# A change to a kernel

A Trainium2 kernel in Tile. Each change is traced through the code before it is run; then its result is given, and at the end why.

## The inputs

From the reference program:

~~~python
D_MODEL = 1024
BATCH = 1
SEQ = 512
DEPTH = 2
N_MIXERS = 2
MIX_WIDTH = D_MODEL
X_WIDTH = D_MODEL // 4
N_X_HEADS = 4
X_HEAD_DIM = X_WIDTH // N_X_HEADS
SEQ_MIX_WIDTH = MIX_WIDTH - X_WIDTH
LIN_HEAD_DIM = 128
N_LIN_HEADS = SEQ_MIX_WIDTH // LIN_HEAD_DIM
CONV_WIDTH = 4
CHUNK = 64
SB_HEAD_DIM = 64
N_SB_HEADS = SEQ_MIX_WIDTH // SB_HEAD_DIM
SB_BLOCK = 128
N_MEM = 256
D_FF = 4 * D_MODEL
EPS = 1e-6
N_A_LAYERS = (DEPTH + 1) // 2
N_B_LAYERS = DEPTH // 2
IN_A = 4 * SEQ_MIX_WIDTH + 2 * N_LIN_HEADS + X_WIDTH
IN_B = 3 * SEQ_MIX_WIDTH + X_WIDTH
DEPTH_2 = 1
MEM_LEN = 256
POOL_WIDTH = D_MODEL // 2
POOL_WINDOWS = (2, 4, 8, 16)
POOL_GROUPS = len(POOL_WINDOWS)
POOL_GROUP_WIDTH = POOL_WIDTH // POOL_GROUPS
DIFF_HEADS = 4
DIFF_HEAD_DIM = 64
DIFF_V_DIM = 2 * DIFF_HEAD_DIM
Q_WIDTH = DIFF_HEADS * 2 * DIFF_HEAD_DIM
ATTN_WIDTH = DIFF_HEADS * DIFF_V_DIM
MIX_WIDTH_2 = POOL_WIDTH + ATTN_WIDTH
Q_BLOCK = 128
ROPE_THETA = 10000.0
CROSS_HEADS = 4
NORM_EPS = 1e-6
def setup_inputs(seed=0):
    out = dict(first_inputs(seed))
    for name, value in second_inputs(seed + 1).items():
        if name != "x":
            out[name + "_2"] = value
    return out
def setup_inputs(seed=0):
    import zlib
    import numpy as np
    out = dict(_drawn_inputs(seed))
    spreads = {}
    factors = {'mem_norm': 3.485,
     'dt_bias_a': 8.0,
     'g_mix_2': 8.0,
     'pool_scale_2': 8.0,
     'lambda_q1_2': 8.0,
     'lambda_k1_2': 8.0,
     'lambda_q2_2': 4.113,
     'lambda_k2_2': 8.0,
     'g_subln_2': 34.511,
     'g_cross_2': 8.0,
     'g_mem_2': 8.0,
     'g_mlp_2': 16.411,
     'g_final_2': 8.03}
    for name, (base, spread) in spreads.items():
        noise = np.random.default_rng([zlib.crc32(name.encode()), seed]).standard_normal(out[name].shape)
        drawn = base * np.exp(spread * noise) if base else spread * noise
        out[name] = jnp.asarray(drawn.astype(out[name].dtype))
    for name, factor in factors.items():
        out[name] = (out[name] * factor).astype(out[name].dtype)
    return out
~~~

## The kernel

This version passes the check below. Parts that the changes do not touch are left out, as marked.

~~~python
import itertools
import math
from contextlib import ExitStack, contextmanager
import numpy as np
import concourse.bacc as bacc
import concourse.bass as bass
import concourse.tile as tile
from concourse import bass_utils, mybir
F32 = mybir.dt.float32
F32R = mybir.dt.float32r
BF16 = mybir.dt.bfloat16
AF = mybir.ActivationFunctionType
# ... lines 13 to 15 left out
T, D, FF, M, W, P = 512, 1024, 4096, 256, 768, 128
NT = T // P
EPS = 1e-6
LIN_H, SB_H, X_H, DIFF_H = 6, 12, 4, 4
# ... lines 20 to 22 left out
TB = 3
# ... lines 24 to 37 left out
def constants():
# ... lines 39 to 42 left out
    out["ntri"] = -(i[:, None] >= i[None, :]).astype(f)
    lev = []
    for level in range(LEV0, 7):
        b = 1 << level
        s, c = i[:, None], i[None, :]
        lev.append(((s // (2 * b) == c // (2 * b)) & ((c // b) % 2 == 1) & ((s // b) % 2 == 0)).astype(f))
# ... lines 49 to 64 left out
def arrange(a):
    f = {k: np.asarray(v) for k, v in a.items()}
# ... lines 67 to 83 left out
    for b in range(SB_H // 2):
# ... lines 85 to 113 left out
    return {k: np.ascontiguousarray(v) for k, v in o.items()}
LAG_Z=2
LAG_L=8
LAG_A=8
LAG_M=4
SPACE=1
LAG_T=2
# ... lines 121 to 140 left out
SB_ABS=(0,)
ZB=4
SBBANKS=dict(ps="A", tp="ps", z="BC", o="D", fa="E", late="BC")
AB=3
# ... lines 145 to 156 left out
class Net:
    def __init__(self, ctx, tc, I, out):
        self.tc, self.nc, self.I, self.out, self.ctx = tc, tc.nc, I, out, ctx
        nc = self.nc
        pool = lambda n, **k: ctx.enter_context(tc.tile_pool(name=n, bufs=1, **k))
        self.cp, self.wp, self.hp = pool("const"), pool("weights"), pool("acts")
# ... lines 163 to 170 left out
        self.clock, self.stamps, self.lag = 0.0, {}, (LAG_M, LAG_M, 1.5)
# ... lines 172 to 206 left out
    def psum(self, **uses):
        self.uses = {use: itertools.cycle(tags) for use, tags in uses.items() if tags.isupper()}
        self.uses.update({use: self.uses[other] for use, other in uses.items() if not other.isupper()})
    def bank(self, use, shape=(P, 512)):
        tag = next(self.uses[use])
        return self.ps.tile(list(shape), F32, name=use, tag=tag, bufs=1 if tag in "DE" else 2)
# ... lines 213 to 215 left out
    def wchunk(self, ap, into=None):
        n = ap.shape[-1]
        s = self.wp.tile([P, D], F32, name="ws", tag="ws", bufs=3)
        self.nc.sync.dma_start(s[:, :n], ap)
        if into is None:
            h = self.wp.tile([P, D], F32R, name="wh", tag="wh", bufs=WB)
# ... lines 222 to 225 left out
        for c in range(0, n, step):
            c = slice(c, c + step)
# ... lines 228 to 230 left out
    def mm(self, out, lhs, rhs, start, stop, more=False):
        self.clock += math.prod(rhs.shape[1:]) * (1 if rhs.dtype == F32R else 4) / 2400
        return self.nc.tensor.matmul(out, lhs, rhs, start=start, stop=stop or more, skip_group_check=more)
# ... lines 234 to 236 left out
    def weave(self, chains, work):
        value = lambda t: t() if callable(t) else t
        self.clock = work_at = 0.0
        at = {c: next(c) for c in chains}
        while at or work:
            due = [c for c, t in at.items() if value(t) <= self.clock]
            if due:
                at[due[0]] = next(due[0], None)
                if at[due[0]] is None:
                    del at[due[0]]
# ... lines 247 to 250 left out
            else:
                self.clock = min(map(value, [*at.values(), work_at]))
# ... lines 253 to 258 left out
    def stamped(self, key, delay):
        return lambda: self.stamps.get(key, math.inf) + delay
    def mm3(self, out, lhs, rhs, start, stop):
        mm = self.mm
        mm(out, lhs[0], rhs[0], start=start, stop=False)
        mm(out, lhs[0], rhs[1], start=False, stop=False)
        return mm(out, lhs[1], rhs[0], start=False, stop=stop)
# ... lines 266 to 271 left out
    def square_sum(self, np_, src, acc, junk=None):
        if junk is None:
            junk = np_.tile([P, 512], BF16, name="junk", tag="junk")
        self.nc.scalar.activation(junk, src, AF.Square, scale=1 / 32.0, accum_out=acc)
    def rstd(self, np_, ss):
        nc = self.nc
        v = np_.tile([P, 1], F32, name="v", tag="v", bufs=4)
        nc.vector.scalar_tensor_tensor(out=v, in0=ss[:, 0:1], scalar=EPS, in1=ss[:, 1:2], op0=ALU.add, op1=ALU.add)
# ... lines 280 to 283 left out
    def norming(self, np_, src, g, hi, lo, t, bank="tp", keep=True, junk=None):
# ... lines 285 to 292 left out
        for j, y in enumerate(ys):
            nc.vector.scalar_tensor_tensor(out=y, in0=src[j], scalar=r, in1=g[j], op0=ALU.mult, op1=ALU.mult)
        yield self.clock + LAG_Y
        for j, y in enumerate(ys):
            tp = self.bank(bank, (P, 4, P))
            for k in range(4):
                i = self.turn(tp[:, k, :], y[:, k * P:(k + 1) * P])
                self.late.setdefault(t, []).append(i)
            c = slice(t * P, (t + 1) * P)
# ... lines 302 to 309 left out
    def htiles(self):
        return self.quad(self.hp, "h", 4)
    def xhalves(self, t):
        return [self.x[t][:, j * 512:(j + 1) * 512] for j in range(2)]
    def prenorm(self, np_, gname, tiles, bank="tp", kept=False):
# ... lines 315 to 318 left out
    def hblk(self, h, k, cols=slice(None)):
# ... lines 320 to 323 left out
    def projecting(self, wname, blocks, h, done, ahead=0, n=T, banks=("ps",),
                   between=None, release=None):
        todo = list(blocks)
        groups = ([todo[:ahead]] if ahead else []) + [[b] for b in todo[ahead:]]
        if release:
            groups[-2:] = [todo[-2:]]
        for i, group in enumerate(groups):
# ... lines 331 to 334 left out
            runs = [(r, j, ks) for r in (slice(0, n // 2), slice(n // 2, n)) for j in range(len(group))] if split else [
                (slice(0, n), j, ks) for j in range(len(group))]
            if release and len(group) == 2:
                ks = [*range(4, 8), *range(4)] if release > 0 else ks
                runs = [(slice(0, n), j, part) for part in (ks[:4], ks[4:]) for j in range(2)]
            for r, j, part in runs:
                w, p = wc[j], pp[j]
                for k in part:
                    c = slice(k * P, (k + 1) * P)
# ... lines 344 to 346 left out
                if split and r.start == 0:
                    for t, at in ((2, min(1, ahead - 1)), (3, min(ahead, LT3) - 1)):
                        if j == at:
# ... lines 350 to 352 left out
            for b, p in zip(group, pp):
# ... lines 354 to 357 left out
    def out_gemming(self, wd, lhs, n, kt, done, tiles=range(NT), lead=0, corder=None, tag="acc", into=None,
                    hold=None):
        order = list(corder or range(wd.shape[0]))
        wc = {c: self.wchunk(wd[c], into(j) if into else None) for j, c in enumerate(order)}
        acc = {t: self.bank(tag)[:, :n] for t in tiles} if lead else {}
        def go(t, c):
            for k in range(kt):
                s = slice(k * n, (k + 1) * n)
                last = self.mm3(acc[t], lhs(c * kt + k, t), (wc[c][0][:, s], wc[c][1][:, s]), c == order[0] and k == 0,
                                c == order[-1] and k == kt - 1)
                if hold and (order.index(c) - lead) * kt + k == hold:
# ... lines 369 to 389 left out
    def add_normed(self, np_, t, yg, ss, old=None):
        r = self.rstd(np_, ss)
        for j in range(2):
            x, c = self.xhalves(t)[j], slice(j * 512, (j + 1) * 512)
            self.nc.vector.scalar_tensor_tensor(out=x, in0=yg[:, c], scalar=r, in1=x if old is None else old[:, c],
                                                op0=ALU.mult, op1=ALU.add)
    def mix_out(self, tp, wname, mixed, gname, corder, after, lead=3, store=True):
# ... lines 397 to 400 left out
        for nh in range(2):
            def done(t, p):
                c = slice(nh * 512, (nh + 1) * 512)
                if g is None:
                    nc.vector.tensor_tensor(out=self.x[t][:, c], in0=p, in1=self.x[t][:, c], op=ALU.add)
# ... lines 406 to 415 left out
            self.out_gemm(self.I[wname][nh], lambda k, t: self.hblk(mixed, k, slice(t * P, (t + 1) * P)), 512, 2, done,
# ... lines 417 to 423 left out
    SCHEME = (("b11", "a11", "x", (0, 0, 1)), ("b21", "a12", "y", (0, 0, 1)), ("t1", "s1", "z", (1, 1, -1)),
# ... lines 425 to 430 left out
    def operand_tiles(self, tp):
        tiles = [self.hp.tile([P, 4, T], F32R, name="h", tag="h", bufs=4) for _ in range(4)]
# ... lines 433 to 450 left out
    def wclass(self, tp, wq, name, held):
        tile_, src = self.CLASS[name]
        out = []
        for half in range(2):
# ... lines 455 to 458 left out
            else:
                s = held[tile_, half]
                self.nc.gpsimd.dma_start(s, wq[half, src], accum_op=ALU.add)
            h = self.wp.tile([P, D], F32R, name="wh", tag="wh", bufs=WB)
            l = self.wp.tile([P, D], F32R, name="wl", tag="wl", bufs=WB)
            self.split(h, l, s)
            out.append((h, l))
        return out
    def quarter(self, tp, wq, ops, read):
        held, banks = {}, {}
        ahead = [self.wclass(tp, wq, self.SCHEME[0][0], held)]
        for n, (name, operand, bank, what) in enumerate(self.SCHEME):
            if n + 1 < len(self.SCHEME):
                ahead.append(self.wclass(tp, wq, self.SCHEME[n + 1][0], held))
            w = ahead.pop(0)
            g, s = divmod(self.OPERANDS.index(operand), 2)
            places = [(half, p) for half in range(2) for p in range(2)] if n == 0 else [
                (half, p) for p in range(2) for half in range(2)]
            for half, p in places:
# ... lines 478 to 480 left out
                first = n == [x[2] for x in self.SCHEME].index(bank)
                for j in range(2):
                    m, c = half * 2 + j, slice(j * 512, (j + 1) * 512)
                    t = slice(p * P, (p + 1) * P)
                    lhs = tuple(o[g][:, s, m, t] for o in ops)
                    last = None
                    for x, y in ((0, 0), (0, 1), (1, 0)):
                        last = self.mm(acc, lhs[x], w[half][y][:, c], first and m + x + y == 0, m == 3 and x == 1, True)
                if half:
                    read(p, acc, *what, n, last)
    def mlp(self, tp, i, h, post, after):
# ... lines 492 to 503 left out
        final = {(th, ch): n for n, (_, _, _, (th, ch, _)) in enumerate(self.SCHEME)}
        for f in range(4):
            ops = self.operand_tiles(tp)
            pair = {}
            def relu2(b, p):
                b -= f * 8
                if b % 2 == 0:
                    pair[0] = tp.tile([P, 8, T // 2], F32, name="relu", tag="relu", bufs=1)
                r = pair[0][:, 0::7, :] if b % 2 == 0 else pair[0][:, 1::5, :]
# ... lines 513 to 515 left out
                if b % 2:
                    self.combine(pair[0], ops, b // 2)
            self.project(f"wu{i}", range(f * 8, f * 8 + 8), h, relu2, 0 if f else 5)
            def read(p, acc, th, ch, sign, n, last, f=f):
                t = p + 2 * th
                c = slice(ch * 512, (ch + 1) * 512)
                op = ALU.add if sign > 0 else ALU.subtract
# ... lines 523 to 528 left out
                if f == 0 and n == [x[3][:2] for x in self.SCHEME].index((th, ch)):
                    nc.scalar.activation(y[t][:, c], acc, AF.Copy, scale=float(sign))
# ... lines 531 to 560 left out
    def mem_norming(self, loaded, np_, bank):
        g, m, hi, lo = loaded
        for t in range(2):
            yield from self.norming(np_, m[t], g, hi, lo, t, bank, False)
    def mem_norm(self, pool, np_, src, gname, bank="tp"):
# ... lines 566 to 570 left out
    def mem_kving(self, layer, mh, kdone, vdone):
        yield from self.projecting(f"wmk{layer}", range(2), mh, kdone, n=M)
        yield from self.out_gemming(self.I[f"wmv{layer}"][0], lambda kb, t: self.hblk(mh, kb, slice(t * P, (t + 1) * P)),
# ... lines 574 to 579 left out
    def softmax_rows(self, pool, np_, s, n, scale):
# ... lines 581 to 584 left out
        nc.vector.tensor_scalar(m, m, -scale, None, op0=ALU.mult)
        p = self.half(np_).rearrange("p (j n) -> p j n", j=j)
        z = pool.tile([P, j], F32, name="z", tag="z", bufs=4)
        for q in range(j):
            nc.scalar.activation(p[:, q, :], s[:, q, :], AF.Exp, bias=m[:, q:q + 1], scale=scale,
# ... lines 590 to 601 left out
    def attending(self, pool, np_, scores, scale, tag):
# ... lines 603 to 605 left out
        for half in range(2):
            s = self.bank(tag, (P, 2, M))
            for j in range(2):
                scores(s[:, j, :], slice((half * 2 + j) * P, (half * 2 + j + 1) * P))
            ps.append(self.softmax_rows(pool, np_, s, M, scale))
# ... lines 611 to 623 left out
    def mem_heading(self, pool, np_, h, q, k, v, mix, tag):
        r, b = slice((h % 2) * 64, (h % 2) * 64 + 64), h // 2
        def scores(s, c):
            self.mm3(s, (q[0][r, b, c], q[1][r, b, c]), (k[0][r, b, :], k[1][r, b, :]), True, True)
        pt = yield from self.attending(pool, np_, scores, 0.125, tag)
        yield self.clock + 1.5
        self.stacked_av(lambda: self.half(np_), [(v[j][:, h], *pt[j], 0) for j in range(2)], mix[6 + b], r, tag)
    def stacked_av(self, scratch, terms, dst, r, tag):
# ... lines 632 to 634 left out
        for j, (v, ph, pl, t0) in enumerate(terms):
            vv = v.rearrange("p a d -> p (a d)")
            self.mm(o[:, t0:], vv, pl, start=j == 0, stop=False)
            self.mm(o[:, t0:], vv, ph, start=False, stop=j == n - 1)
        tmp = scratch()
        nc.scalar.activation(tmp[r, :], o[64:128, :], AF.Copy)
        nc.vector.tensor_tensor(out=dst[r, :], in0=o[0:64, :], in1=tmp[r, :], op=ALU.add)
# ... lines 642 to 644 left out
    def layer0(self, h, fp, dp, rest):
        st = {}
        def first(b, p):
            if b == 0:
                st["ba"] = self.half(fp)
                self.nc.scalar.activation(st["ba"], p, AF.Copy)
            else:
                done0(b, p)
        heads = [self.delta_head(dp, hd) for hd in range(LIN_H)]
        done0 = heads[0]["take"]
        self.project("wia", range(4), h, first, 4, banks=("ps",), between=rest.norms)
        mix = rest.mix()
        self.delta_setup(dp, st["ba"])
# ... lines 658 to 666 left out
        def take(b, p):
            hd = (b - 1) // 3
            heads[hd]["take"](b, p)
            if b % 3 == 0:
                self.stamps["in", hd] = self.clock
        scanned, gated = set(), set()
        def gate(b, p):
# ... lines 674 to 681 left out
            gated.add(b)
        def work():
            for o in ORDER0.split():
                n = [int(c) for c in o[1:]]
                if o[0] == "h":
                    if n[0] > 1:
                        yield self.stamped(("prepared", n[0] - 2), 0)
                    yield from self.projecting("wia", range(1 + 3 * n[0], 4 + 3 * n[0]), h, take)
                elif o[0] == "m":
                    yield self.stamped("mh", 2)
                    for j in n:
                        yield from self.mem_kving(j, mh, *((keep(0), keep(1)) if j else (kd, vd)))
                elif o[0] == "q":
                    memq.extend(self.mem_q(fp))
                    yield from self.projecting("wia", (19, 20), h, lambda b, p: memq[1](b - 19, p))
                    self.stamps["mq"] = self.clock
                else:
                    yield from self.projecting("wia", [21 + c for c in n], h, gate, release=1 if n[-1] == 5 else None)
        def prepare():
            for hd in range(LIN_H):
                yield self.stamped(("in", hd), LAG_I)
                yield from self.delta_prepare(dp, hd, heads[hd])
                self.stamps["prepared", hd] = self.clock
        def invert():
            for hd in range(LIN_H):
                yield self.stamped(("prepared", hd), LAG_U)
                yield from self.delta_inverse(dp, heads[hd])
                self.stamps["inverse", hd] = self.clock
        def scan():
            for hd in range(LIN_H):
                yield self.stamped(("inverse", hd), LAG_C)
                yield from self.delta_scan(dp, hd, heads[hd], mix[hd], gated)
                scanned.add(hd)
                self.stamps["scanned", hd] = self.clock
        def memory():
            yield from self.mem_norming(mload, fp, "fa")
            self.stamps["mh"] = self.clock
            for hd in range(X_H):
                yield self.stamped("mq", 2)
                yield from self.mem_heading(fp, fp, hd, memq[0], k, v, mix, "fa")
        mload = self.mem_load(fp, fp, "mem", "g_mem")
        mh = mload[2:]
        self.stamps = {("in", 0): 0.0}
        self.weave([scan(), invert(), prepare(), memory()], work())
        return self.split_mixed(mix, (6, 7, 0, 1, 2, 3, 4, 5))
    def sigmoid(self, t, y):
        nc = self.nc
        nc.scalar.activation(t, y, AF.Exp, scale=-1.0)
        nc.scalar.activation(t, t, AF.Ln, bias=1.0)
        nc.scalar.activation(t, t, AF.Exp, scale=-1.0)
    def delta_setup(self, dp, ba):
# ... lines 733 to 740 left out
        al = dp.tile([P, LIN_H], F32, name="al")
        nc.sync.dma_start(al, self.I["alog"].partition_broadcast(P))
        db = dp.tile([P, LIN_H], F32, name="db")
        nc.sync.dma_start(db, self.I["dtb"].partition_broadcast(P))
        nc.scalar.activation(al, al, AF.Exp)
# ... lines 746 to 752 left out
        nc.scalar.activation(beta, tp[:, :, 0:LIN_H], AF.Exp, scale=-1.0)
        nc.vector.tensor_scalar(beta, beta, 1.0, None, op0=ALU.add)
        nc.vector.reciprocal(beta, beta)
        a, e = new("a"), new("e")
        nc.vector.tensor_tensor(out=a, in0=tp[:, :, LIN_H:2 * LIN_H], in1=bc(db), op=ALU.add)
        nc.scalar.activation(e, a, AF.Abs)
        nc.scalar.activation(e, e, AF.Exp, scale=-1.0)
        nc.scalar.activation(e, e, AF.Ln, bias=1.0)
        nc.vector.scalar_tensor_tensor(out=a, in0=a, scalar=0.0, in1=e, op0=ALU.max, op1=ALU.add)
        g = new("gdec")
        nc.vector.scalar_tensor_tensor(out=g, in0=a, scalar=-1.0, in1=bc(al), op0=ALU.mult, op1=ALU.mult)
        cs = self.bank("acc")
        f = lambda t: t.rearrange("p c h -> p (c h)")
        self.mm(cs[:, 0:24], self.tri, f(g), start=True, stop=True)
        self.mm(cs[:, 32:56], self.ones, f(g), start=True, stop=True)
        gc, egc, ekd, elast = new("gc"), new("egc"), e, a
        nc.vector.tensor_copy(f(gc), cs[:, 0:24])
        nc.scalar.activation(f(egc), f(gc), AF.Exp)
        nc.scalar.activation(f(elast), cs[:, 32:56], AF.Exp)
        nc.vector.tensor_tensor(out=f(ekd), in0=cs[:, 32:56], in1=f(gc), op=ALU.subtract)
        nc.scalar.activation(f(ekd), f(ekd), AF.Exp)
        self.d = dict(beta=beta, gc=gc, egc=egc, ekd=ekd, elast=elast)
    def inv_norm(self, t, scale, use="o", eps=None):
        nc = self.nc
        s = self.bank(use)
        self.mm(s, self.ones, t, start=True, stop=True)
        nc.scalar.activation(t, s, AF.Ln, scale=scale, bias=eps or self.eps)
        nc.scalar.activation(t, t, AF.Exp, scale=-0.5)
    def delta_head(self, dp, hd):
# ... lines 782 to 785 left out
        def take(b, p):
# ... lines 787 to 790 left out
            nc.scalar.activation(o, p, AF.Copy, scale=w[:, 3:4])
            for s in (1, 2, 3):
                nc.vector.scalar_tensor_tensor(out=o[:, s:], in0=p[:, :T - s], scalar=w[:, 3 - s:4 - s],
                                               in1=o[:, s:], op0=ALU.mult, op1=ALU.add)
# ... lines 795 to 799 left out
    def delta_prepare(self, dp, hd, st):
        nc, d = self.nc, self.d
        q, k, v = (st[j] for j in range(3))
        mm = self.mm
# ... lines 804 to 818 left out
        nc.scalar.activation(du, du, AF.Exp)
        eg = v3(tmp())
        nc.scalar.activation(eg, gb, AF.Exp)
# ... lines 822 to 828 left out
        nc.scalar.activation(ss, ss, AF.Ln, bias=self.eps)
        nc.scalar.activation(rk, ss, AF.Exp, scale=0.5)
        nc.scalar.activation(ss, ss, AF.Exp, scale=-1.0)
# ... lines 832 to 839 left out
        if hd > 1:
            yield self.stamped(("scanned", hd - 2), 0)
        G = self.bank("acc", s3)
        for c in t4:
            mm(G[:, c, :], k[:, c, :], k[:, c, :], start=True, stop=True)
# ... lines 845 to 852 left out
        for c in t4:
            nc.scalar.activation(vs[:, c, :], vt[:, c, :], AF.Copy, scale=rk[:, c:c + 1])
        Q = self.bank("acc", s3)
        for c in t4:
            mm(Q[:, c, :], k[:, c, :], q[:, c, :], start=True, stop=True)
# ... lines 858 to 864 left out
        nc.vector.tensor_reduce(out=m, in_=cm.rearrange("p c (b j) -> p c j b", j=NEAR), axis=AX.X, op=ALU.add)
        flat = lambda t: t.rearrange("p c j -> p (c j)")
        nc.vector.tensor_copy(u, self.eye.unsqueeze(1).broadcast_to([P, NT, NEAR]))
        nc.vector.tensor_tensor(out=u[:, :, NEAR - 1:], in0=u[:, :, NEAR - 1:], in1=m[:, :, NEAR - 1:], op=ALU.add)
        for j in range(NEAR - 2, 0, -1):
# ... lines 870 to 872 left out
            nc.vector.tensor_tensor(out=u[:, :, j:], in0=u[:, :, j:], in1=row[:, :, j:], op=ALU.add)
        U = big("U", 2)
# ... lines 875 to 879 left out
        st.update(q=q, q2=q2, k=k, intra=intra, nt=nt, kd=kd, vs=vs, U=U, br=br, nbr=nbr)
    def delta_inverse(self, dp, st):
        nc, mm, s3, t4, nt, U = self.nc, self.mm, [P, NT, P], range(NT), st["nt"], st["U"]
# ... lines 883 to 888 left out
        for lev in range(7 - LEV0):
# ... lines 890 to 895 left out
            n, m = (slice(0, P // 2), slice(P // 2, P)) if last else (slice(0, P), slice(0, P))
            ap = self.bank("inv", s3)[m, :, n]
            for c in t4:
                mm(ap[:, c, :], cm[n, c, m], X[n, c, n], start=True, stop=True)
# ... lines 900 to 902 left out
            if not last:
                z = self.bank("inv", s3)
                for c in t4:
                    mm(half(z, 0)[:, c], U[:, c, :], half(A, 0)[:, c], start=True, stop=True)
# ... lines 907 to 913 left out
        for c in t4:
            mm(half(zt, 1)[n, c], A[:, c, :], half(U, 1)[m, c], start=True, stop=True)
        nc.vector.tensor_tensor(out=half(U, 1)[n], in0=half(U, 1)[n], in1=half(zt, 1)[n], op=ALU.subtract)
        yield self.clock + LAG_C
    def delta_scan(self, dp, hd, st, dst, gated):
        nc, mm, s3, t4, d = self.nc, self.mm, [P, NT, P], range(NT), self.d
        q, k, intra, kd, vs, U, br, nbr = (st[n] for n in ("q", "k", "intra", "kd", "vs", "U", "br", "nbr"))
        op = self.bank("scan", s3)
        S = None
        for c in t4:
            v = vs[:, c, :]
            if S is not None:
                vp = self.bank("scan")[:, :P]
                mm(vp, k[:, c, :], S, start=True, stop=True)
                nc.vector.scalar_tensor_tensor(out=v, in0=vp, scalar=d["egc"][:, c, hd:hd + 1], in1=v, op0=ALU.mult,
                                               op1=ALU.subtract)
                mm(op[:, c, :], S, q[:, c, :], start=True, stop=False)
                yield self.clock + LAG_D
            vp = self.bank("scan")[:, :P]
            mm(vp, U[:, c, :], v, start=True, stop=True)
            vn = dp.tile([P, P], F32, name="vn", tag="vn", bufs=2)
            nc.scalar.activation(vn, vp, AF.Copy, scale=(br if S is None else nbr)[:, c:c + 1])
            yield self.clock + LAG_D
            mm(op[:, c, :], vn, intra[:, c, :], start=S is None, stop=True)
            if c < NT - 1:
                sp = self.bank("scan")[:, :P]
                mm(sp, kd[:, c, :], vn, start=True, stop=True)
                S2 = dp.tile([P, P], F32, name="S", tag="S", bufs=2)
                if S is None:
                    nc.vector.tensor_copy(S2, sp)
                else:
                    nc.vector.scalar_tensor_tensor(out=S2, in0=S, scalar=d["elast"][:, c, hd:hd + 1], in1=sp,
                                                   op0=ALU.mult, op1=ALU.add)
                S = S2
                yield self.clock + LAG_D
        of = op.rearrange("p c d -> p (c d)")
        rn = dp.tile([P, T], F32, name="t", tag="t", bufs=TB0)
        nc.scalar.activation(rn, of, AF.Square)
        nc.vector.scalar_tensor_tensor(out=rn, in0=st["q2"], scalar=P * P * EPS, in1=rn, op0=ALU.mult, op1=ALU.add)
        yield self.clock + LAG_S0
        self.inv_norm(rn, 1 / 128.0, "scan", self.qeps)
        gated = hd in gated
        out = rn if gated else dst
        nc.vector.scalar_tensor_tensor(out=out, in0=of, scalar=self.onorm, in1=rn, op0=ALU.mult, op1=ALU.mult)
        if gated:
            nc.vector.tensor_tensor(out=dst, in0=dst, in1=rn, op=ALU.mult)
    def layer1(self, h, fp, hp, rest):
        nc = self.nc
        ntri = self.const("ntri", hp, True)
        nones = self.filled(hp, [P, P], -1.0, "nones", F32R)
        pairs = [[] for _ in range(6)]
        def take(b, p):
            a = hp.tile([P, T], F32R, name="qkh", tag="qkh", bufs=4)
            l = hp.tile([P, T], F32R, name="qkl", tag="qkl", bufs=4)
            if b % 2:
                nc.scalar.activation(a, p, AF.Copy, scale=0.125)
                nc.vector.scalar_tensor_tensor(out=l, in0=p, scalar=0.125, in1=a.bitcast(F32),
                                               op0=ALU.mult, op1=ALU.subtract)
            else:
                self.split(a, l, p)
            pairs[b // 2].append((a, l))
            if len(pairs[b // 2]) == 2:
                self.stamps["pair", b // 2] = self.clock
        v = {}
        def values(g):
            def done(t, p):
                v[t, g] = hp.tile([P, 4, 2, 64], F32R, name="sv", tag="sv", bufs=8)
                self.split(v[t, g][:, :, 0, :], v[t, g][:, :, 1, :], p.rearrange("p (h d) -> p h d", h=4))
                self.stamps["v", g] = self.clock
            yield from self.out_gemming(self.I["wibv"][g], lambda k, t: self.hblk(h, k, slice(t * P, (t + 1) * P)),
                                        256, 4, done, tag="ps")
        self.project("wib", range(4), h, take, 4, banks=("ps", "ps", "late", "late"), between=rest.norms)
        mix = rest.mix()
        k, vv, kd, vd = self.mem_kv_tiles(fp)
        q, qd = self.mem_q(fp)
        if self.kv_next is None:
            self.mem_kv(1, self.mem_norm(fp, fp, "mem", "g_mem", "fa"), kd, vd)
        else:
            for j, f in ((0, kd), (1, vd)):
                kv = self.half(fp)
                self.nc.sync.dma_start(kv, self.kv_next[:, j].rearrange("p a m -> p (a m)"))
                for b in range(2):
                    f(b, kv[:, b * M:(b + 1) * M])
        def memq(b, p):
            qd(b - 12, p)
            self.stamps["mq"] = self.clock
        def work():
            for o in ORDER.split():
                if o == "mq":
                    yield from self.projecting("wib", (12, 13), h, memq)
                elif o[0] == "v":
                    yield from values(int(o[1]))
                else:
                    b = int(o[1])
# ... lines 1008 to 1024 stand in the diff
                yield self.stamped(("tails", hd), LAG_A)
                self.sb_out(hp, hd, st[hd], [v[t, hd // 4][:, hd % 4] for t in range(NT)], mix[hd // 2])
        def memory():
            for hd in range(X_H):
                yield self.stamped("mq", 2)
                yield from self.mem_heading(fp, fp, hd, q, k, vv, mix, "fa")
        self.stamps = {("pair", 0): 0.0, ("pair", 1): 0.0}
        self.weave([outs(), tails(), scores(), memory()], work())
        return self.split_mixed(mix)
    SB_PLACE = {0: (0, 0), 1: (1, 0), 3: (1, 384), 2: (2, 0)}
    SB_USED = [512, 512, 256]
    def sb_tile(self, hp, use, i, dt, bufs):
        n = self.SB_USED[i]
        b = bufs[1] if i == 2 else bufs[0]
        return hp.tile([P, n], dt, name=f"{use}{n}", tag=f"{use}{n}", bufs=b)
    def sb_views(self, banks):
        return {j: banks[i][:, o:o + T - j * P] for j, (i, o) in self.SB_PLACE.items()}
    def sb_split(self, hp, i, t, use, bufs):
        H, L = (self.sb_tile(hp, use + x, i, F32R, bufs) for x in "hl")
        for j, (bi, o) in self.SB_PLACE.items():
            if bi == i:
# ... lines 1046 to 1104 stand in the diff
                        [(v[j], st["ah"][j], st["al"][j], j * P) for j in range(4)], dst, r, "o")
    def strictly_before(self, t):
        self.nc.gpsimd.affine_select(out=t, in_=t, pattern=[[1, P]], compare_op=ALU.is_gt, fill=0.0, base=0,
                                     channel_multiplier=-1)
    def mixer2(self, h, bp, rest):
        nc = self.nc
        self.ones = self.filled(bp, [P, P], 1.0, "ones")
        qk, v = {}, {}
        cos, sin, swap = self.const("cos", bp), self.const("sin", bp), self.const("swap", bp, True)
        tmp = lambda: bp.tile([P, T], F32, name="w", tag="w", bufs=4)
        rotary = {}
        def rope(b, p):
            raw = bp.tile([P, T], F32R, name="rh", tag="rh", bufs=2)
            rl = bp.tile([P, T], F32R, name="rl", tag="rl", bufs=2)
            self.split(raw, rl, p)
            t1 = tmp()
            nc.vector.tensor_tensor(out=t1, in0=p, in1=cos, op=ALU.mult)
            rotary[b] = raw, rl, t1
            self.stamps["raw", b] = self.clock
        def rotate(b):
            raw, rl, t1 = rotary[b]
            sw = self.bank("sw")
            self.mm(sw, swap, rl, start=True, stop=False)
            self.mm(sw, swap, raw, start=False, stop=True)
            t2 = tmp()
            nc.vector.tensor_tensor(out=t2, in0=sw, in1=sin, op=ALU.mult)
            nc.vector.tensor_tensor(out=t1, in0=t1, in1=t2, op=ALU.add)
            a = bp.tile([P, T], F32R, name="qh", tag="qh", bufs=4)
            l = bp.tile([P, T], F32R, name="ql", tag="ql", bufs=4)
            self.split(a, l, t1)
            qk[b] = (a, l)
            self.stamps["qk", b] = self.clock
        def first(b, p):
            rope(b, p)
            rotate(b)
        self.project("wi2", [4, 8, 5, 9], h, first, 4, banks=("ps", "ps", "s", "s"), between=rest.norms)
        mix = rest.mix()
        self.diff_setup(bp)
        self.pool_setup(bp)
        for t in range(NT):
            v[t] = [bp.tile([P, 512], F32R, name="dv", tag="dv", bufs=8) for _ in range(2)]
        def values(g):
            c = slice(g * 256, (g + 1) * 256)
            def done(t, p):
                self.split(v[t][0][:, c], v[t][1][:, c], p)
                self.stamps["v", g] = self.clock
            yield from self.out_gemming(self.I["wi2v"][g], lambda k, t: self.hblk(h, k, slice(t * P, (t + 1) * P)),
                                        256, 4, done, tag="ps")
        pooled = {}
        def pool(b, p):
            pooled[b] = self.pool_group(bp, b, p, tmp)
            self.stamps["pool", b] = self.clock
        def gate(b, p):
            t = bp.tile([P, T], F32, name="gt", tag="gt", bufs=4)
            self.sigmoid(t, p)
            gates[b - 12] = t
            close(b - 12)
        gates, ready = {}, set()
        def close(k):
            if k in gates and k in ready:
                nc.vector.tensor_tensor(out=mix[k], in0=mix[k], in1=gates[k], op=ALU.mult)
        def work():
            for o in ORDER2.split():
                if o[0] == "v":
                    yield from values(int(o[1]))
                else:
                    done = {"u": pool, "q": rope, "k": rope, "g": gate}[o[0]]
                    b = [{"u": 0, "q": 4, "k": 8, "g": 12}[o[0]] + int(j) for j in o[1:]]
                    yield from self.projecting("wi2", b, h, done, release=-1 if b[-1] == 19 else None)
        def ropes():
            for b in (6, 10, 7, 11):
                yield self.stamped(("raw", b), LAG_R)
                rotate(b)
        def pools():
            for b in range(4):
                yield self.stamped(("pool", b), LAG_P)
                o = self.bank("o")
                c = slice(b * P, (b + 1) * P)
                self.mm3(o, (self.wpl[0][:, c], self.wpl[1][:, c]), pooled[b], True, True)
                nc.scalar.activation(mix[b], o, AF.Copy, scale=self.pscale[:, b:b + 1])
                ready.add(b)
                close(b)
        soft, at = {}, {}
        def scores():
            for hd in range(DIFF_H):
                yield self.stamped(("qk", 4 + hd), LAG_Q)
                yield self.stamped(("qk", 8 + hd), LAG_Q)
                for b in range(NT):
                    soft[hd, b] = self.diff_scores(bp, b, qk[4 + hd], qk[8 + hd], tmp)
                    self.stamps["soft", hd, b] = self.clock
                    yield self.clock + LAG_S
        def turns():
            for hd in range(DIFF_H):
                yield self.stamped(("out", hd - 1), 0) if hd else 0
                at[hd] = [bp.tile([P, 4, T], F32R, name="at", tag="at", bufs=3) for _ in range(2)]
                for b in range(NT):
                    yield self.stamped(("soft", hd, b), LAG_X)
# ... lines 1202 to 1205 left out
                    tq = slice(b * P, n)
                    self.split(at[hd][0][:, :b + 1, tq], at[hd][1][:, :b + 1, tq],
                               av[:, :n].rearrange("p (j q) -> p j q", j=b + 1))
                self.stamps["at", hd] = self.clock
        def outs():
            for hd in range(DIFF_H):
                yield self.stamped(("v", hd // 2), LAG_V)
                yield self.stamped(("at", hd), LAG_V)
                o = self.bank("o")
                e = slice(hd * P, (hd + 1) * P)
                for j in range(NT):
                    self.mm3(o[:, j * P:], (v[j][0][:, e], v[j][1][:, e]),
                             (at[hd][0][:, j, j * P:], at[hd][1][:, j, j * P:]), j == 0, j == NT - 1)
                self.stamps["out", hd] = self.clock
# ... lines 1220 to 1225 left out
                ready.add(4 + hd)
                close(4 + hd)
        self.stamps = {("qk", b): 0.0 for b in (4, 5, 8, 9)}
        self.weave([outs(), turns(), scores(), ropes(), pools()], work())
        return self.split_mixed(mix)
    def diff_setup(self, bp):
# ... lines 1232 to 1234 left out
        pr = bp.tile([P, 2, 64], F32, name="lpr")
        l4 = lm.rearrange("p (a b d) -> p a b d", a=2, b=2)
        nc.vector.tensor_tensor(out=pr, in0=l4[:, :, 0, :], in1=l4[:, :, 1, :], op=ALU.mult)
        s = bp.tile([P, 2], F32, name="ls")
        nc.vector.tensor_reduce(out=s, in_=pr, axis=AX.X, op=ALU.add)
        nc.scalar.activation(s, s, AF.Exp)
        self.lam = bp.tile([P, 1], F32, name="lamv")
        nc.vector.tensor_tensor(out=self.lam, in0=s[:, 0:1], in1=s[:, 1:2], op=ALU.subtract)
        nc.vector.tensor_scalar(self.lam, self.lam, LAM_INIT, None, op0=ALU.add)
# ... lines 1244 to 1249 left out
    def diff_scores(self, bp, b, q, k, tmp):
        nc = self.nc
        n = (b + 1) * P
        tq = slice(b * P, (b + 1) * P)
        ps, zs, ss = [], [], [self.bank("s")[:, :n] for _ in range(2)]
        for i, j in ((0, 0), (0, 1), (1, 0)):
            for c, s in enumerate(ss):
                r = slice(c * 64, c * 64 + 64)
                self.mm(s, q[i][r, tq], k[j][r, :n], start=i + j == 0, stop=False)
        for s in ss:
            self.mm(s[:, b * P:], self.ident_r, self.causal_r, start=False, stop=True)
        for s in ss:
# ... lines 1262 to 1266 left out
            nc.scalar.activation(p, s, AF.Exp, bias=m, scale=0.125, accum_out=z)
            nc.vector.reciprocal(z, z)
            ps.append(p)
            zs.append(z)
        nc.vector.tensor_tensor(out=zs[1], in0=zs[1], in1=self.lam, op=ALU.mult)
        nc.vector.tensor_scalar(ps[1], ps[1], zs[1], None, op0=ALU.mult)
        nc.vector.scalar_tensor_tensor(out=ps[0], in0=ps[0], scalar=zs[0], in1=ps[1], op0=ALU.mult, op1=ALU.subtract)
# ... lines 1274 to 1279 left out
    def pool_group(self, bp, g, p, tmp):
# ... lines 1281 to 1285 left out
        while sh < w:
            nx = tmp()
            nc.vector.tensor_copy(nx[:, :sh], cur[:, :sh])
            nc.vector.tensor_tensor(out=nx[:, sh:], in0=cur[:, sh:], in1=cur[:, :T - sh], op=ALU.add)
# ... lines 1290 to 1299 left out
    def cross2(self, xp, mixed):
# ... lines 1301 to 1311 left out
        for hd in range(X_H):
            if hd % 2 == 0:
                def vdone(t, p):
                    c = slice(hd * 256, hd * 256 + 512)
                    self.split(v[t][0][:, c], v[t][1][:, c], p)
                self.out_gemm(self.I["wcv"][hd // 2], lambda kb, t: self.hblk(mh, kb, slice(t * P, (t + 1) * P)), 512,
# ... lines 1318 to 1320 left out
            def scores(s, c):
# ... lines 1322 to 1324 left out
            pt = self.attend(xp, xp, scores, 1 / 16.0, "acc")
            for b in range(2):
                kb = 2 * hd + b
                o = self.bank("acc")
                for j in range(2):
                    e = slice(kb * P, (kb + 1) * P)
# ... lines 1331 to 1333 left out
class Rest:
    def __init__(self, net, pool, h, kept):
        self.net, self.pool, self.h, self.kept = net, pool, h, kept
    def norms(self):
# ... lines 1338 to 1341 left out
        with net.sooner(OFF_N):
            for d, x in zip(self.kept or (), net.x):
# ... lines 1344 to 1351 left out
def build(tc, I, out, stages="012"):
    with ExitStack() as ctx:
# ... lines 1354 to 1363 left out
        net.psum(tp="ABCDE")
# ... lines 1365 to 1370 left out
        for i in range(2):
            if str(i) not in stages:
                continue
# ... lines 1374 to 1380 left out
            with net.pool(f"tail{i}") as tp:
# ... lines 1382 to 1407 left out
        with net.pool("tail2") as tp:
# ... lines 1409 to 1412 left out
            def final(t):
# ... lines 1414 to 1417 left out
                for j in range(2):
                    c = slice(j * 512, (j + 1) * 512)
# ... lines 1420 to 1425 left out
def kernel(**inputs):
    arrays = arrange(inputs)
    nc = bacc.Bacc("TRN2", target_bir_lowering=False, num_devices=1)
    aps = {k: nc.dram_tensor(k + "_dram", v.shape, F32, kind="ExternalInput").ap() for k, v in arrays.items()}
# ... lines 1430 to 1432 left out
    r = bass_utils.run_bass_kernel_spmd(nc, [{k + "_dram": v for k, v in arrays.items()}], core_ids=[0])
    return np.asarray(r.results[0]["out_0_dram"]).reshape(1, T, D)
~~~

## The check

Each version is built for the chip and then run in the instruction-level simulator with its race detector on. The run must end, and the outputs must be finite and agree with the reference within bounds. A version can fail by a data race, a semaphore race, a deadlock, NaN or inf, wrong values, a read of memory that it has not written, or a refusal by the build. The simulator fills memory that was never written with NaN and refuses most reads of bytes that still belong to an earlier tile. Tile gives a tile its slot at its first write; tiles of one tag take their slots in the order in which the code first writes them, while other ready work may be reordered; a deadlock over slots is found when the kernel is built.

## Change 1, to the kernel above

~~~diff
--- before.py
+++ after.py
@@ -1008,17 +1008,19 @@
                     yield from self.projecting("wib", (2 * b, 2 * b + 1), h, take)
         st, self.zbank = [{} for _ in range(SB_H)], {}
         def scores():
-            for hd in range(SB_H):
-                yield self.stamped(("pair", hd // 2), 2.5)
-                if hd:
-                    yield self.stamped(("scores", hd - 1), SPACE)
-                yield from self.sb_scores(hp, hd, *pairs[hd // 2], st[hd])
-                self.stamps["scores", hd] = self.clock
+            for pr in range(SB_H // 2):
+                yield self.stamped(("pair", pr), 2.5)
+                if pr:
+                    yield self.stamped(("tails", 2 * pr - 2), SPACE)
+                yield from self.sb_scores(hp, pr, *pairs[pr], st)
         def tails():
-            for hd in range(SB_H):
-                yield self.stamped(("scores", hd), LAG_L)
-                yield from self.sb_tails(hp, hd, st[hd], ntri, nones)
-                self.stamps["tails", hd] = self.clock
+            for pr in range(SB_H // 2):
+                for i, needs in ((1, 2), (2, 2), (0, 0)):
+                    for hd in (2 * pr, 2 * pr + 1):
+                        yield self.stamped(("scores", hd, needs), LAG_L)
+                        self.sb_tails(hp, hd, i, st[hd], ntri, nones)
+                        if i == 0:
+                            self.stamps["tails", hd] = self.clock
         def outs():
             for hd in range(SB_H):
                 yield self.stamped(("v", hd // 4), 1.5)
@@ -1046,59 +1048,65 @@
                 self.strictly_before(t[:, o:o + P])
         self.split(H, L, t)
         return H, L
-    def sb_scores(self, hp, hd, k, q, st):
-        nc = self.nc
-        r = slice((hd % 2) * 64, (hd % 2) * 64 + 64)
-        zs, lh, ll = {}, {}, {}
+    def sb_scores(self, hp, pr, k, q, st):
+        nc = self.nc
+        heads = (2 * pr, 2 * pr + 1)
+        for hd in heads:
+            st[hd].update(zs={}, lh={}, ll={})
         for n, i in enumerate((1, 2, 0)):
             if i == 0:
                 yield self.clock + LAG_Z
-            yield self.stamped(("z", 3 * hd + n - ZB), 0) if 3 * hd + n >= ZB else 0
-            zb = zs[i] = self.bank("z")
-            self.zbank[hd, i] = 3 * hd + n
+            at = 6 * pr + 2 * n
+            for m in (at, at + 1):
+                yield self.stamped(("z", m - ZB), 0) if m >= ZB else 0
+            for e, hd in enumerate(heads):
+                st[hd]["zs"][i] = self.bank("z")
+                self.zbank[hd, i] = at + e
             first = True
             for j, (bi, o) in self.SB_PLACE.items():
                 if bi == i:
                     kc, qc = slice(j * P, (j + 1) * P), slice(j * P, T)
                     for x, y in ((0, 0), (0, 1), (1, 0)):
-                        self.mm(zb[:, o:o + T - j * P], k[x][r, kc], q[y][r, qc], first, True, True)
+                        for e, hd in enumerate(heads):
+                            r = slice(e * 64, e * 64 + 64)
+                            self.mm(st[hd]["zs"][i][:, o:o + T - j * P], k[x][r, kc], q[y][r, qc], first, True, True)
                         first = False
             u = self.SB_USED[i]
-            z = zb[:, :u]
-            t = hp.tile([P, T], F32, name="t", tag="t", bufs=TB)[:, :u]
-            if i in SB_ABS:
-                nc.scalar.activation(t, z, AF.Abs)
-                nc.scalar.activation(t, t, AF.Exp, scale=-1.0)
-                nc.scalar.activation(t, t, AF.Ln, bias=1.0)
-                nc.vector.scalar_tensor_tensor(out=t, in0=z, scalar=0.0, in1=t, op0=ALU.max, op1=ALU.add)
-            else:
-                nc.vector.tensor_scalar(t, z, 40.0, None, op0=ALU.min)
-                nc.scalar.activation(t, t, AF.Exp)
-                nc.scalar.activation(t, t, AF.Ln, bias=1.0)
-                nc.vector.tensor_tensor(out=t, in0=z, in1=t, op=ALU.max)
-            lh[i], ll[i] = self.sb_split(hp, i, t, "l", (4, 2))
-        st.update(zs=zs, lh=self.sb_views(lh), ll=self.sb_views(ll))
-    def sb_tails(self, hp, hd, st, ntri, nones):
-        nc, mm, lh, ll = self.nc, self.mm, st["lh"], st["ll"]
-        ah, al = {}, {}
-        for i in (2, 1, 0):
-            if i == 0:
-                yield self.clock + LAG_T
-            tb = st["zs"][i]
-            for j, (bi, o) in self.SB_PLACE.items():
-                if bi != i:
-                    continue
-                tail = tb[:, o:o + T - j * P]
-                for l in (lh, ll):
-                    mm(tail, ntri, l[j], False, True, True)
-                    for b in range(j + 1, 4):
-                        mm(tail[:, (b - j) * P:], nones, l[b], False, True, True)
-            u = self.SB_USED[i]
-            a = hp.tile([P, T], F32, name="a", tag="a", bufs=AB)[:, :u]
-            nc.scalar.activation(a, tb[:, :u], AF.Exp)
-            self.stamps["z", self.zbank[hd, i]] = self.clock
-            ah[i], al[i] = self.sb_split(hp, i, a, "a", (2, 1))
-        st.update(ah=self.sb_views(ah), al=self.sb_views(al))
+            for hd in heads:
+                z = st[hd]["zs"][i][:, :u]
+                t = hp.tile([P, T], F32, name="t", tag="t", bufs=TB)[:, :u]
+                if i in SB_ABS:
+                    nc.scalar.activation(t, z, AF.Abs)
+                    nc.scalar.activation(t, t, AF.Exp, scale=-1.0)
+                    nc.scalar.activation(t, t, AF.Ln, bias=1.0)
+                    nc.vector.scalar_tensor_tensor(out=t, in0=z, scalar=0.0, in1=t, op0=ALU.max, op1=ALU.add)
+                else:
+                    nc.vector.tensor_scalar(t, z, 40.0, None, op0=ALU.min)
+                    nc.scalar.activation(t, t, AF.Exp)
+                    nc.scalar.activation(t, t, AF.Ln, bias=1.0)
+                    nc.vector.tensor_tensor(out=t, in0=z, in1=t, op=ALU.max)
+                st[hd]["lh"][i], st[hd]["ll"][i] = self.sb_split(hp, i, t, "l", (4, 2))
+                self.stamps["scores", hd, i] = self.clock
+    def sb_tails(self, hp, hd, i, st, ntri, nones):
+        nc, mm = self.nc, self.mm
+        place = {j: (bi, slice(o, o + T - j * P)) for j, (bi, o) in self.SB_PLACE.items()}
+        l = lambda w, j: st[w][place[j][0]][:, place[j][1]]
+        tb = st["zs"][i]
+        for j, (bi, o) in self.SB_PLACE.items():
+            if bi != i:
+                continue
+            tail = tb[:, o:o + T - j * P]
+            for w in ("lh", "ll"):
+                mm(tail, ntri, l(w, j), False, True, True)
+                for b in range(j + 1, 4):
+                    mm(tail[:, (b - j) * P:], nones, l(w, b), False, True, True)
+        u = self.SB_USED[i]
+        a = hp.tile([P, T], F32, name="a", tag="a", bufs=AB)[:, :u]
+        nc.scalar.activation(a, tb[:, :u], AF.Exp)
+        self.stamps["z", self.zbank[hd, i]] = self.clock
+        st.setdefault("a", {})[i] = self.sb_split(hp, i, a, "a", (2, 1))
+        if i == 0:
+            st.update({"a" + x: self.sb_views({n: st["a"][n][y] for n in range(3)}) for y, x in enumerate("hl")})
     def sb_out(self, hp, hd, st, v, dst):
         r = slice((hd % 2) * 64, (hd % 2) * 64 + 64)
         self.stacked_av(lambda: hp.tile([P, T], F32, name="av", tag="av"),
~~~

### Trace

1. The diff, hunk by hunk.
 - `scores()`: loops over 6 pairs, gated on `("pair", pr)` and, after the first, on `("tails", 2 * pr - 2)`; passes the whole list `st`.
 - `tails()`: per pair, block order 1, 2, 0, with the two heads interleaved inside each block; waits on the new key `("scores", hd, needs)`; `sb_tails` is called plainly for one block.
 - `sb_scores`: two z banks per block (tags B and C), matmuls of the two heads alternating, tags `t`, `lh512`, `ll512`, `lh256`, `ll256`.
 - `sb_tails`: one block of one head, tags `a`, `ah512`, `al512`, `ah256`, `al256`; the views are built when `i == 0`.

2. `scores()` and its stamps, trip pr=0. n=0 gives `at = 0`, n=1 gives 2, n=2 gives 4. At n=2 the waits are on `("z", 0)` and `("z", 1)`, the i=1 banks of heads 0 and 1. Who sets them? `self.stamps["z", self.zbank[hd, i]]` in the i=1 tails. Those need `("scores", hd, 2)`, set at n=1, before the n=2 wait. Trip pr=1, n=0: `at = 6`, waits on z 2 and 3 (the i=2 tails of pair 0). At n=1, `at = 8`, waits on z 4 and 5 (the i=0 tails). Trip pr=5: `at` is 30, 32, 34, the same distances. The generators therefore never all stand at `math.inf`, and tracing reaches its end.

3. z slots. `bank` cycles "BC" with 2 slots per tag, so z number m takes the slot of m-4, matching ZB=4. Both heads' tiles are created before either is written, and the first writes come e=0 and then e=1, on different tags. The cycle order and the write order agree.

4. Accumulation flags. In block 1, j=1 covers columns 0:384 and j=3 covers 384:512. `first` is True for the (0,0) product of j=1 for both heads, because `first = False` stands after the `e` loop. The flagged matmul clears the bits of the whole 2 KiB bank, as the Trainium skill states on its PSUM page, so j=3 overwrites where its bits are clear, and later products add. Each head has its own bank, so one head's clear does not reach the other's sums.

5. Do alternating row groups collide in PSUM? Head 0 reads partitions 0:64 and head 1 reads 64:128, which are different row tiles. Unordered writes from different row tiles of one tiling mode into one bank and quadrant are the hazard; here the tag is B for e=0 and C for e=1, so the banks differ. This place is clean.

6. Names in the new `sb_tails`. `l("lh", j)` reads `st["lh"][bank]` sliced at the place of j. Block 1 needs j=1, 2, 3, that is tiles 1 and 2; block 2 needs j=2, 3, also tiles 2 and 1; block 0 needs all three. `needs` is 2, 2, 0, and the scores run 1, 2, 0, so each tile exists before it is read. `st` is one head's dict in `sb_tails` and the list in `sb_scores`, and the call sites agree.

7. The l slots: `sb_split(hp, i, t, "l", (4, 2))` gives 4 slots of `lh512` and 2 of `lh256`. One pair writes four 512 tiles, (1,h0), (1,h1), (0,h0), (0,h1), and two 256 tiles. The next pair's first write needs one of these slots released, and the last reader of (1,h0) and of (0,h0) is the i=0 tail of h0. That tail needs no l tile of the next pair, so nothing in this tag closes a cycle by itself.

8. The a slots: `sb_split(hp, i, a, "a", (2, 1))` reaches `sb_tile`, where `b = bufs[1] if i == 2 else bufs[0]`. So `ah512` and `al512` have 2 slots each, and `ah256` and `al256` have 1 each. Before the change one head finished all its blocks first: in `ah512` the writes were (1,h0), (0,h0), then (1,h1) after `sb_out` of h0. The two slots held exactly one head.

9. After the change the first writes of `ah512` in pair 0 run:
 - (1,h0) into slot 0,
 - (1,h1) into slot 1,
 - (0,h0), which needs a slot to be released,
 - (0,h1).
 Can slot 0 or slot 1 be released before (0,h0) is written?

10. The last readers of (1,h0) are the `stacked_av` matmuls of `sb_out` for head 0, for j=1 and j=3. The term list is `[(v[j], st["ah"][j], st["al"][j], j * P) for j in range(4)]`, and j=0 carries `start=j == 0`. By `SB_PLACE`, j=0 lies in block 0, that is in (0,h0). The j=0 matmuls write all of `o[:, 0:]`, and the j=1 matmuls accumulate into `o[:, 128:]` of the same bank, so they follow j=0.

11. The circle is then: the write of (0,h0) needs the release of (1,h0) in slot 0; that needs the j=1 and j=3 products of head 0; those follow the j=0 product; that one reads (0,h0). Could slot 1 serve instead? (1,h1) is read last by `sb_out` of head 1, whose j=0 product needs (0,h1), written after (0,h0) in the same tag. No reordering of other ready work opens either path.

12. The 256 tag tightens this. (2,h1) must take the single `ah256` slot of (2,h0), which is released only by `sb_out` of head 0, again needing (0,h0). Steps 9 to 11 close the cycle without it. `al512` and `al256` repeat both waits.

13. Do stamps save it? `outs()` yields on `("tails", hd)`, which is only trace-time ordering of emission. It is set when the i=0 tail has been emitted, so tracing goes on, but no slot is freed by it.

14. Other places. `a` with AB=3 is freed by its own split, and `t` likewise. No tag grows in slots or size, so space does not change. The engines of the moved instructions are the same as before.

15. Ranking: the slot cycle in `ah512` is certain on every schedule, arises in the very first pair, and concerns slot allocation, so it comes before any simulated value. Nothing else found is a fault. The forecast is a deadlock over slots, found when the kernel is built.

Verdict before the run: it deadlocks (chance of passing: 3 in 100).

### Result

The version deadlocked.

~~~text
DeadlockException: Deadlock detected!
Tile ah256_7065 (needed by I-7068, InstActivation from kernel.py::214) is waiting for a slot of tag 'ah256' (without tag= or offset=, a tile's tag is its name) of pool 'mixer1' (bufs=1); all of that tag's slots are held by ah256_7054.
Tile ah512_7161 (needed by I-7164, InstActivation from kernel.py::214) is waiting for a slot of tag 'ah512' (without tag= or offset=, a tile's tag is its name) of pool 'mixer1' (bufs=2); all of that tag's slots are held by ah512_7026, ah512_7042.
Tile a_7362 (needed by I-7363, InstActivation from kernel.py::1105) is waiting for a slot of tag 'a' (without tag= or offset=, a tile's tag is its name) of pool 'mixer1' (bufs=3); all of that tag's slots are held by a_7063, a_7159, a_7174.
Tile z_7408 (needed by I-7410, InstMatmult from kernel.py::233) is waiting for a slot of tag 'B' of pool 'psum' (bufs=2); all of that tag's slots are held by z_7181, z_7217.
Tile z_7409 (needed by I-7411, InstMatmult from kernel.py::233) is waiting for a slot of tag 'C' of pool 'psum' (bufs=2); all of that tag's slots are held by z_7182, z_7218.
Tile qkh_7604 (needed by I-7606, InstActivation from kernel.py::214) is waiting for a slot of tag 'qkh' (without tag= or offset=, a tile's tag is its name) of pool 'mixer1' (bufs=4); all of that tag's slots are held by qkh_6777, qkh_6781, qkh_7116, qkh_7245.
Tile ps_7673 (needed by I-7674, InstMatmult from kernel.py::233) is waiting for a slot of tag 'A' of pool 'psum' (bufs=2); all of that tag's slots are held by ps_7485, ps_7614.
Tile wh_8207 (needed by I-8209, InstActivation from kernel.py::214) is waiting for a slot of tag 'wh' (without tag= or offset=, a tile's tag is its name) of pool 'weights' (bufs=4); all of that tag's slots are held by wh_7669, wh_7784, wh_7945, wh_8100.
[cut]
~~~

## Trying a fix

Steps 8 to 12 found this fault. ah512_7161 is block 0 of head 0, and its holders ah512_7026 and ah512_7042 are block 1 of both heads. ah256_7065 is block 2 of head 1, behind ah256_7054. The lines for a, B, C and the rest follow; the message is cut. A repair must write only head 0 before its output.

~~~diff
--- before.py
+++ after.py
@@ -1105,5 +1105,9 @@
         nc.scalar.activation(a, tb[:, :u], AF.Exp)
         self.stamps["z", self.zbank[hd, i]] = self.clock
-        st.setdefault("a", {})[i] = self.sb_split(hp, i, a, "a", (2, 1))
+        raw = st.setdefault("raw", {})
+        raw[i] = a
+        if hd % 2 == 0 or i == 0:
+            for n in list(raw):
+                st.setdefault("a", {})[n] = self.sb_split(hp, n, raw.pop(n), "a", (2, 1))
         if i == 0:
             st.update({"a" + x: self.sb_views({n: st["a"][n][y] for n in range(3)}) for y, x in enumerate("hl")})
~~~

The `ah512` writes become two of head 0, then two of head 1; `ah256` gets one of each, so `sb_out` of head 0 can free both. Each z bank is still released by its `Exp`. Head 1 now keeps two `a` tiles while the third slot of AB=3 serves head 0 and then block 0 of head 1: exactly enough. Space is unchanged. The risk is a hidden cycle through left-out orders or a later value fault. Chance of passing: 87 in 100.

The patched version passed the check.

The pass bears out the cause: with the slot counts kept, changing the order of first writes of `ah` and `al` is enough; the patched version was not run on a chip. The patch cures the fault for the check. It gives up head 1's early splits, held until its block 0, and with them the spare room in `a`; the interleaved scores stay. "A repair must write only head 0" is too strong: it concerns `ah` and `al`, and more slots there would also break this circle (not run).

## Why change 1 failed

The rule is the check's own: tiles of one tag are first written in code order, so once every slot of a tag is held by a tile whose last reader needs a tile of that tag that is not yet written, no slot is released, and reordering other ready work does not help.

Before the change, `for hd in range(SB_H)` around a whole-head `sb_tails` protected these lines: the counts `(2, 1)` hold exactly one head, and its `sb_out` needed no `ah` or `al` tile of the next head.

On a chip. The build stops while the instructions are being ordered, so no program exists and nothing reaches a chip.

The trace in hindsight. The forecast was right. Steps 8 to 11 decided it, and they hold. Step 12's `ah256` wait is in the message, listed first, yet it depends on the `ah512` circle: given room there and in `al512`, head 0's `sb_out` could run and free the single `ah256` slot (not run). Step 5's B and C placement agrees with the message.

Step 14's statement on `a` rests on the left-out body of `split`; `a` fills in the message because those splits cannot start. The trace named no second fault, and the patched version showed none in the check.

To carry over. When a change interleaves two producers over tags sized for one, list the first writes per tag in code order. At each write that finds every slot held, ask whether every holder's last reader needs, directly or through a wait on another tag, this tile or a later one of the tag. A holder whose reader needs a later tile is harmless while that tile can still get a slot.
